# A change to a kernel

A Trainium2 kernel in Tile for eight cores. Each change is traced through the code before it is run; then its result is given, and at the end why.

## The inputs

From the reference program:

~~~python
D_MODEL = 1024
BATCH = 1
SEQ = 256
DEPTH = 2
CHUNK = 64
Q_BLOCK = 128
EPS = 1e-6
A_HEADS = 8
A_NOPE = 64
A_ROPE = 32
A_VDIM = 64
A_QLORA = 256
A_KVLORA = 128
ROPE_THETA = 10000.0
B_HEADS = 4
B_DIM = 64
POOL_WINDOWS = (2, 4, 8, 16)
POOL_CH = 64
A_WIDTH = A_HEADS * A_VDIM
B_WIDTH = B_HEADS * B_DIM
C_WIDTH = len(POOL_WINDOWS) * POOL_CH
D_MIX = A_WIDTH + B_WIDTH + C_WIDTH
A_IN = A_QLORA + A_KVLORA + A_ROPE
B_IN = 3 * B_WIDTH
D_IN = A_IN + B_IN + C_WIDTH
N_GROUPS = 4
EXPERTS_PER_GROUP = 8
TOP_K_INNER = 2
D_EXPERT = 256
kernel_name = 'hybrid_mla_stickbreak_pool_hmoe'
_drawn_inputs = setup_float32
def setup_float32(seed: int = 0) -> dict:
    key = jax.random.key(0)
    ks = jax.random.split(key, 20)
    L, D = DEPTH, D_MODEL
    def nrm(k, shape, fan_in):
        return jax.random.normal(k, shape, jnp.float32) * (fan_in ** -0.5)
    def gain(k, shape):
        return 1.0 + 0.02 * jax.random.normal(k, shape, jnp.float32)
    return {
        'x': jax.random.normal(ks[0], (BATCH, SEQ, D), jnp.float32),
        'norm1_g': gain(ks[1], (L, D)),
        'w_in': nrm(ks[2], (L, D, D_IN), D),
        'q_norm_g': gain(ks[3], (L, A_QLORA)),
        'w_uq': nrm(ks[4], (L, A_QLORA, A_HEADS * (A_NOPE + A_ROPE)), A_QLORA),
        'kv_norm_g': gain(ks[5], (L, A_KVLORA)),
        'w_ukv': nrm(ks[6], (L, A_KVLORA, A_HEADS * (A_NOPE + A_VDIM)), A_KVLORA),
        'pool_w': nrm(ks[7], (L, len(POOL_WINDOWS), POOL_CH, POOL_CH), POOL_CH),
        'pool_scale': gain(ks[8], (L, C_WIDTH)),
        'w_out': nrm(ks[9], (L, D_MIX, D), D_MIX),
        'norm2_g': gain(ks[10], (L, D)),
        'w_group': nrm(ks[11], (L, D, N_GROUPS), D),
        'b_group': 0.01 * jax.random.normal(ks[12], (L, N_GROUPS), jnp.float32),
        'w_expert': nrm(ks[13], (L, D, N_GROUPS * EXPERTS_PER_GROUP), D),
        'b_expert': 0.01 * jax.random.normal(ks[14], (L, N_GROUPS * EXPERTS_PER_GROUP), jnp.float32),
        'w_gate': nrm(ks[15], (L, N_GROUPS, EXPERTS_PER_GROUP, D, D_EXPERT), D),
        'w_up': nrm(ks[16], (L, N_GROUPS, EXPERTS_PER_GROUP, D, D_EXPERT), D),
        'w_down': nrm(ks[17], (L, N_GROUPS, EXPERTS_PER_GROUP, D_EXPERT, D), D_EXPERT),
        'final_g': gain(ks[18], (D,)),
    }
def setup_float32(seed=0):
    import zlib
    import numpy as np
    out = dict(_drawn_inputs(seed))
    spreads = {}
    factors = {'q_norm_g': 8.0, 'kv_norm_g': 2.823, 'b_group': 3.026, 'final_g': 8.481, 'b_expert': 3.218}
    for name, (base, spread) in spreads.items():
        noise = np.random.default_rng([zlib.crc32(name.encode()), seed]).standard_normal(out[name].shape)
        drawn = base * np.exp(spread * noise) if base else spread * noise
        out[name] = __import__('jax').numpy.asarray(drawn.astype(out[name].dtype))
    for name, factor in factors.items():
        out[name] = (out[name] * factor).astype(out[name].dtype)
    return out
def setup_inputs():
    return {k: jnp.asarray(v).astype(jnp.bfloat16) for k, v in setup_float32(0).items()}
~~~

## The kernel

This version passes the check below. Parts that the changes do not touch are left out, as marked.

~~~python
import numpy as np
import concourse.bass as bass
from concourse import mybir
BF = mybir.dt.bfloat16
F16 = mybir.dt.float16
F32 = mybir.dt.float32
U16 = mybir.dt.uint16
ALU = mybir.AluOpType
ACT = mybir.ActivationFunctionType
AX = mybir.AxisListType
ALLC = ("core_a", "core_b", "hbm")
G8 = [list(range(8))]
# ... lines 13 to 28 left out
for _n, _w in (("ident", 128), ("nident", 128), ("ident_big", 128), ("mneg", 128), ("lneg", 128), ("neg8", 128),
               ("utri", 128), ("ones", 128), ("iota1", 32)):
# ... lines 31 to 33 left out
def _consts():
# ... lines 35 to 41 left out
    put("ident_big", BIG * (p == c))
    put("mneg", -BIG * (p >= c))
# ... lines 44 to 46 left out
    put("ones", 1.0)
# ... lines 48 to 50 left out
    for g, w in enumerate((2, 4, 8, 16)):
# ... lines 52 to 72 left out
def kernel(tc, ins, outs):
    nc = tc.nc
    a16, es_np, wm_np, f32_np, mk_np = _consts()
    cc_d = nc.inline_tensor(np.concatenate([a16.view(np.uint16), f32_np.view(np.uint16)], 1), name="cc")
# ... lines 77 to 80 left out
    idb_d = nc.inline_tensor(np.eye(128).astype(ml_dtypes.bfloat16), name="idb")
# ... lines 82 to 84 left out
    with tc.sbuf_pool(name="cst", bufs=1) as cp, tc.sbuf_pool(name="wk", bufs=1) as wk, tc.sbuf_pool(name="wp", bufs=6) as wp, \
            tc.psum_pool(name="psa", bufs=5) as ppa, tc.psum_pool(name="psb", bufs=3) as ppb, \
            tc.manual_schedule(engines={mybir.EngineType.PE, mybir.EngineType.Activation, mybir.EngineType.DVE, mybir.EngineType.SP}):
        def ps(shape=(128, 512), dt=F32):
            return ppa.tile(list(shape), dt, tag="psa", name="psa")
        def psB(shape=(128, 512), dt=F32):
# ... lines 91 to 96 stand in the diff
        c16 = cct[:, 0:C16_W].bitcast(F16)
        cf = cct[:, C16_W:C16_W + 520].bitcast(F32)
        es = cp.tile([32, 1024], F16, name="es")
# ... lines 100 to 115 stand in the diff
        epst = {}
        for key, v in (("1", EPS), ("k", EPS * EPS), ("q", 96 * EPS * EPS), ("1024", 1024 * EPS)):
            epst[key] = cp.tile([128, 1], F32, name=f"eps{key}")
            nc.gpsimd.memset(epst[key][:], v)
        def keep_warm(n, after=None):
            pw_ = psB()
# ... lines 122 to 131 stand in the diff
        wr = [cp.tile([128, 36], BF, name=f"wr{l}") for l in range(2)]
        wrf = [cp.tile([128, 36], F32, name=f"wrf{l}") for l in range(2)]
        pw = [cp.tile([64, 32], BF, name=f"pw{l}") for l in range(2)]
        bias = cp.tile([128, 2, 36], BF, name="bias")
        wgu = [[None] * 4 for l in range(2)]
        wd = [cp.tile([128, 4, 2, 1024], BF, name=f"wd{l}") for l in range(2)]
        gbc = cp.tile([128, 128], BF, name="gbc")
        wmt = cp.tile([128, 384], F16, name="wmt")
        qk = [cp.tile([98, 2, 256], (F32, F16)[l], name=f"qk{l}") for l in range(2)]
        bulk = []
        def bdma(o, i):
            d = nc.sync.dma_start(out=o, in_=i)
            n = len(bulk)
            if n >= 4:
                tc.add_manual_dep(d.ins, bulk[n - 4].name, SYNC, reason="bulk pacing")
            bulk.append(d.ins)
        def gate(n, behind):
# ... lines 149 to 159 stand in the diff
                         (wA[l][:, :, 512:576], w[:, :, bass.ds(hb * 64 + 672, 64)]),
                         (wA[l][:, :, 576:608], w[:, :, bass.ds(pid * 32 + 928, 32)]),
                         (wA[l][:, :, 608:672], w[:, :, bass.ds(hb * 64 + 1184, 64)])):
                if l == 0:
                    nc.sync.dma_start(out=a, in_=b)
                else:
                    bdma(a, b)
        def load_small(l, eng):
            eng.dma_start(out=wuq[l][:, :, 0:96], in_=ins["w_uq"][l].rearrange("(k p) c -> p k c", p=128))
            eng.dma_start(out=wukv[l][:], in_=ins["w_ukv"][l])
        def swaps(l):
            e = (nc.gpsimd, nc.vector)[l]
            e.tensor_copy(wA[l][:, :, 416:432], wA[l][:, :, 400:416])
            e.tensor_copy(wA[l][:, :, 432:448], wA[l][:, :, 384:400])
            e.tensor_copy(wuq[l][:, :, 96:112], wuq[l][:, :, 80:96])
            e.tensor_copy(wuq[l][:, :, 112:128], wuq[l][:, :, 64:80])
        def load_small2(l, eng, eng2):
            nc.sync.dma_start(out=pw[l][:], in_=ins["pool_w"][l, bass.ds(hb, 1), :, bass.ds((pid % 2) * 32, 32)].rearrange("a c d -> (a c) d"))
            o = ins["w_out"][l]
# ... lines 179 to 181 left out
            eng2.dma_start(out=wr[l][:, 0:32], in_=ins["w_expert"][l])
            eng2.dma_start(out=wr[l][:, 32:36], in_=ins["w_group"][l])
        def load_moe(l):
            for e in range(4):
                wgu[l][e] = wp.tile([128, 8, 512], BF, tag="wgu", name=f"wgu{l}{e}")
                for hh in range(2):
                    ks = slice(hh * 4, hh * 4 + 4)
                    bdma(wgu[l][e][:, ks, 0:256], ins["w_gate"][l, 0, e].rearrange("(k p) f -> p k f", p=128)[:, ks])
                    bdma(wgu[l][e][:, ks, 256:512], ins["w_up"][l, 0, e].rearrange("(k p) f -> p k f", p=128)[:, ks])
            for e in range(4):
                for f in range(2):
                    bdma(wd[l][:, e, f], ins["w_down"][l, 0, e, f * 128:f * 128 + 128, :])
        R_G2, R_GQ, R_GK, R_FIN, R_PS = 0, 16, 20, 22, 30
        pq_ = nc.gpsimd.dma_start
        pq_(out=rowsq[0:4, :], in_=ins["q_norm_g"].rearrange("l (k p) -> (l k) p", p=128))
        pq_(out=rowsq[4:6, :], in_=ins["kv_norm_g"].rearrange("l (k p) -> (l k) p", p=128))
        pq_(out=qk[0][96:98], in_=mk_d[:, :, :])
        pq_(out=rows2[0:16, :], in_=ins["norm2_g"].rearrange("l (k p) -> (l k) p", p=128))
        pq_(out=rows2[30:32, 0:32], in_=ins["pool_scale"][:, :])
# ... lines 201 to 204 left out
        nc.sync.dma_start(out=wmt[:], in_=wm_d[bass.ds(hb, 1)].rearrange("a p c -> (a p) c"))
        load_small2(0, nc.sync, nc.gpsimd)
        nc.sync.dma_start(out=xsl[:], in_=x[0, :, bass.ds(nc.sync.snap(pid * 128), 128)].rearrange("(t p) d -> p t d", p=128))
        pq_(out=bias[:, :, 0:32], in_=ins["b_expert"][:, :].unsqueeze(0).broadcast_to([128, 2, 32]))
        pq_(out=bias[:, :, 32:36], in_=ins["b_group"][:, :].unsqueeze(0).broadcast_to([128, 2, 4]))
# ... lines 210 to 215 left out
        nc.sync.dma_start(out=gbc[:], in_=ins["final_g"][bass.ds(nc.sync.snap(pid * 128), 128)].unsqueeze(0).broadcast_to([128, 128]))
        load_moe(1)
        def C(n, rows=128):
            return c16[0:rows, C16[n][0]:C16[n][1]]
        gp = ps((128, 1024), BF)
        nc.tensor.transpose(gp[:, 0:16], rows1[:], idb[0:16, 0:16])
        g1c = cp.tile([128, 16], F32, name="g1c")
        nc.vector.tensor_copy(g1c[:], gp[:, 0:16])
        def act(o, i, f, **kw):
            return nc.scalar.activation(o, i, f, **kw)
        def rsq(o, i, key, scale=1.0, n=128):
            act(o, i, ACT.Ln, bias=epst[key][0:n, :], scale=scale)
            return act(o, o, ACT.Exp, scale=-0.5)
        xg = cp.tile([128, 8, 256], F16, name="xg0")
        x_all = cp.tile([128, 8, 2, 128], F16, name="x_all")
# ... lines 231 to 252 stand in the diff
        gsl = cp.tile([128, 4], F32, name="gsl")
        def prep_gains():
            gp2 = psB((128, 1024), BF)
            nc.tensor.transpose(gp2[:, 0:32], rows2[:], idb[0:32, 0:32])
            nc.vector.tensor_copy(gcol[:], gp2[:, 0:32])
        def prep_late(l):
            if l == 0:
                nc.vector.tensor_scalar_mul(g2x[:], gcol[:, R_G2:R_G2 + 16], 32.0)
                nc.vector.tensor_copy(gsl[:, 0:1], g1c[:, bass.ds(pid_v + 8, 1)])
                nc.vector.tensor_copy(gsl[:, 1:2], gcol[:, bass.ds(pid_v + R_G2, 1)])
                nc.vector.tensor_copy(gsl[:, 2:3], gcol[:, bass.ds(pid_v + (R_G2 + 8), 1)])
            nc.vector.tensor_scalar(wrf[l][:], wr[l][:], gsl[:, 1 + l:2 + l], 32.0, ALU.mult, ALU.mult)
# ... lines 265 to 278 stand in the diff
                inc = cc.remote_dma_broadcast_einops(dst, src, remote_sem=recv, **{how: pat})
                cc.wait_inc(recv, inc, acquire=[dst])
        ones1 = onesf[:, 0:1]
# ... lines 282 to 288 stand in the diff
            dge = wk.tile([128, 2, 128], BF, name="dge")
            dgef = dge[:].rearrange("p t c -> p (t c)")
            rbc = wk.tile([128, 256], F32, name="rbc")
            rt_tok = wk.tile([128, 2], F32, name="rt_tok")
            csr = wk.tile([64, 256], F32, name="csr")
            def norms():
                for t in range(2):
                    nc.vector.tensor_scalar_mul(dg[:, t, :], idb[:], ssq[:, t:t + 1])
                nc.gpsimd.tensor_copy(dge[:], dg[:])
                pr_ = psB()
                nc.tensor.matmul(pr_[:, 0:256], onesf[:], dg[:].rearrange("p t c -> p (t c)"), start=True, stop=True)
                rsq(rbc[:], pr_[:, 0:256], "1", scale=1.0 / 1024)
                nc.gpsimd.tensor_tensor(csr[:], cf[0:64, 0:256], rbc[0:64, :], ALU.mult)
                rsq(rt_tok[:], ssq[:], "1", scale=1.0 / 1024)
            def proj(c0, parts, p=None):
                p = ps() if p is None else p
                n = 8 * len(parts)
                i = 0
                for xx in parts:
                    for k in range(8):
# ... lines 309 to 386 stand in the diff
            nc.tensor.matmul(sc[:, 128:384], qTl[:, 128:256], kTl[:, 0:256], start=True, stop=True)
            sT = ps()
            nc.tensor.matmul(sT[:, 0:256], kTl[:, 0:128], qTl[:, 0:256], start=True, stop=False, skip_group_check=True)
            nc.tensor.matmul(sT[:, 256:384], kTl[:, 128:256], qTl[:, 128:256], start=False, stop=False, skip_group_check=True)
            ez = wk.tile([128, 384], F32, name="ez")
            lz = wk.tile([128, 384], F32, name="lz")
            sp = wk.tile([128, 384], F16, name="sp")
            az = wk.tile([128, 384], F16, name="az")
            act(ez[:], z[:, 0:384], ACT.Exp, scale=0.125)
            nc.vector.tensor_scalar_min(ez[:], ez[:], float(2.0 ** 60))
            act(lz[:], ez[:], ACT.Ln, bias=1.0)
            mx = wk.tile([128, 2], F32, name="mx")
            dgm = wk.tile([128, 2, 128], BF, name="dgm")
            for t in range(2):
                a, b = ((0, 128), (128, 384))[t]
# ... lines 402 to 429 stand in the diff
            nc.tensor.matmul(z[:, 128:256], C("neg8"), sp[:, 256:384], start=False, stop=True, skip_group_check=True)
            act(az[:], z[:, 0:384], ACT.Exp, scale=0.125)
            pd = psB()
            nc.tensor.matmul(pd[0:64, 0:256], vu[:, 0, 32:96], wmt[:, 0:256], start=True, stop=False)
            nc.tensor.matmul(pd[0:64, 128:256], vu[:, 1, 32:96], wmt[:, 256:384], start=False, stop=True)
            dT = wk.tile([64, 256], F16, name="dT")
            nc.vector.tensor_copy(dT[:], pd[0:64, 0:256])
            mixed = wk.tile([128, 256], F16, name="mixed")
            pya = ps()
            nc.tensor.matmul(pya[:, 0:256], va[:, 0, :], pT[:, 0:256], start=True, stop=False)
            nc.tensor.matmul(pya[:, 128:256], va[:, 1, :], pT[:, 256:384], start=False, stop=True)
            if l == 0:
                prep_gains()
            pyc = psB()
            nc.tensor.matmul(pyc[0:32, 0:256], pw[l][:], dT[:], start=True, stop=True)
            pyb = psB()
            nc.tensor.matmul(pyb[0:32, 0:256], vu[:, 0, 0:32], az[:, 0:256], start=True, stop=False)
            last = nc.tensor.matmul(pyb[0:32, 128:256], vu[:, 1, 0:32], az[:, 256:384], start=False, stop=True)
            keep_warm(8, last)
            den = wk.tile([64, 256], F32, name="den")
            act(den[:], pya[64:128, 0:256], ACT.Ln)
            act(den[:], den[:], ACT.Exp, scale=-1.0)
            nc.vector.tensor_tensor(mixed[0:64, :], pya[0:64, 0:256], den[:], ALU.mult)
            nc.vector.tensor_scalar_mul(mixed[96:128, :], pyc[0:32, 0:256], gcol[0:32, R_PS + l:R_PS + l + 1])
            nc.vector.tensor_copy(mixed[64:96, :], pyb[0:32, 0:256])
            gather(every[:], mixed[:], "R p f -> S p R f")
            if l == 0:
                tpx = ps((128, 1024), BF)
                for t in range(2):
                    nc.tensor.transpose(tpx[:, t * 128:t * 128 + 128], xsl[:, t, :], idb[:])
                nc.vector.tensor_copy(xres[0][:], tpx[:, 0:256])
                nc.scalar.copy(xr16[0][:], tpx[:, 0:256])
            prep_late(l)
            pT2 = ps()
# ... lines 464 to 468 left out
            nc.vector.tensor_tensor(xn[:], pT2[:, 0:256], xcur[:], ALU.add)
            sqx = wk.tile([128, 256], BF, name="sqx")
            act(sqx[:], xn[:], ACT.Square)
            plg = ps()
# ... lines 473 to 478 left out
            gather(lg_all[:], lgs[:], "R p f -> S p R f")
            pK = psB()
            for t in range(2):
                for r in range(8):
                    nc.tensor.matmul(pK[:, t * 128:t * 128 + 128], every[:, r, t * 128:t * 128 + 128], wo[l][:, r, :], start=(r == 0), stop=False)
                last = nc.tensor.matmul(pK[:, t * 128:t * 128 + 128], xr16[l][:, t * 128:t * 128 + 128], C("ident"), start=False, stop=True)
            keep_warm(14, last)
            xk = wk.tile([128, 2, 128], F16, name="xk")
            nc.scalar.copy(xk[:].rearrange("p t d -> p (t d)"), pK[:, 0:256])
            gather(x_all[:].rearrange("p r t d -> p r (t d)"), xk[:].rearrange("p t d -> p (t d)"), "R p f -> S p R f")
            ls = wk.tile([128, 2, 37], F32, name="ls")
            rt = wk.tile([128, 2], F32, name="rt")
            m = nc.vector.tensor_reduce(rt[:], lg_all[:, :, 36:74:37].rearrange("p r c -> p c r"), AX.X, ALU.add)
            if l == 0:
                gate(20, m)
            rsq(rt[:], rt[:], "1024")
            nc.vector.tensor_reduce(ls[:].rearrange("p t c -> p (t c)"), lg_all[:].rearrange("p r c -> p c r"), AX.X, ALU.add)
# ... lines 496 to 500 left out
            for t in range(2):
                nc.vector.scalar_tensor_tensor(lg[:, t, :], ls[:, t, 0:36], rt[:, t:t + 1], bias[:, l, :], ALU.mult, ALU.add)
            nc.vector.tensor_reduce(gm[:], lg[:, :, 32:36], AX.X, ALU.max)
            for t in range(2):
                nc.vector.tensor_scalar(pen[:, t, :], lg[:, t, 32:36], gm[:, t:t + 1], -1e30, ALU.is_lt, ALU.mult)
            nc.vector.tensor_tensor(elm[:].rearrange("p t (g e) -> p t g e", g=4), lg[:, :, 0:32].rearrange("p t (g e) -> p t g e", g=4),
                                    pen[:].unsqueeze(3).broadcast_to([128, 2, 4, 8]), ALU.add)
            for t in range(2):
                nc.vector.max(top[:, t, :], elm[:, t, :])
            sel = wk.tile([128, 2, 32], F16, name="sel")
            nc.vector.tensor_tensor(sel[:], elm[:], top[:, :, 1:2].broadcast_to([128, 2, 32]), ALU.is_ge)
# ... lines 512 to 514 left out
            nc.tensor.matmul(pc[:, 32:64], C("ones"), sel[:, 0, :], start=False, stop=True)
# ... lines 516 to 532 left out
            tl = nc.scalar.preload_act_table_set("silu_and_others")
            ts = wk.tile([128, 8, 128], F16, name="ts")
            for h in range(2):
# ... lines 536 to 542 left out
                if h == 0:
                    nc.vector.tensor_tensor(ts[:, 0:4, :], pg[:].rearrange("p (r s) -> p r s", r=4),
                                            gs4.unsqueeze(2).broadcast_to([128, 4, 128]), ALU.mult)
                else:
                    for rr in range(4):
                        act(ts[:, 4 + rr, :], pg[:, rr * 128:rr * 128 + 128], ACT.Copy, scale=gs4[:, rr:rr + 1])
            wsum = wk.tile([128, 2], F32, name="wsum")
            nc.vector.scalar_tensor_tensor(wsum[:], e2[:], 1.0, gs[:], ALU.add, ALU.mult)
            nc.vector.reciprocal(wsum[:], wsum[:])
            cmb = wk.tile([128, 2, 32], F32, name="cmb")
            for t in range(2):
                nc.vector.scalar_tensor_tensor(cmb[:, t, :], ee[:, t, :], wsum[:, t:t + 1], sel[:, t, :], ALU.mult, ALU.mult)
            slr = wk.tile([128, 2, 6], BF, name="slr")
            for t in range(2):
                nc.vector.tensor_copy(slr[:, t, 2:6], cmb[:, t, bass.ds(pid_v * 4, 4)])
            nc.vector.tensor_copy(slr[:, :, 0], rt[:])
            nc.vector.tensor_tensor(slr[:, :, 1], rt[:], slr[:, :, 0], ALU.subtract)
            psl = psB()
            for t in range(2):
                nc.tensor.matmul(psl[:, 0:6], P[:, t].rearrange("p e s -> p (e s)"), slr[:, t, :], start=(t == 0), stop=(t == 1))
            pgu = ps()
            for k in range(8):
                for e in range(4):
                    last_gu = nc.tensor.matmul(pgu[32 * e:32 * e + 32, :], ts[:, k, 32 * e:32 * e + 32], wgu[l][e][:, k, :], start=(k == 0), stop=(k == 7),
                                     tile_position=(0, 32 * e))
            rslot = wk.tile([128, 2], F32, name="rslot")
            nc.vector.tensor_copy(rslot[:, 1:2], psl[:, 0:1])
            nc.vector.tensor_tensor(rslot[:, 0:1], rslot[:, 1:2], psl[:, 1:2], ALU.add)
            cslot = wk.tile([128, 1], F32, name="cslot")
            for e in range(4):
                nc.vector.tensor_tensor(cslot[32 * e:32 * e + 32, :], rslot[32 * e:32 * e + 32, 0:1], psl[32 * e:32 * e + 32, 2 + e:3 + e], ALU.mult)
            pp2 = psB((128, 1024), F16)
            for t in range(2):
                tt = nc.tensor.transpose(pp2[0:32, t * 128:t * 128 + 128], pos[:, t, :], C("ident"))
            posT = wk.tile([32, 256], F16, name="posT")
            nc.vector.tensor_copy(posT[:], pp2[0:32, 0:256])
            sil = wk.tile([128, 256], F32, name="sil")
            si = act(sil[:], pgu[:, 0:256], ACT.Silu, scale=rslot[:, 0:1])
            tl = nc.scalar.preload_act_table_set("natural_log_exp_and_others")
            hid = wk.tile([128, 256], F16, name="hid")
            nc.vector.scalar_tensor_tensor(hid[:], pgu[:, 256:512], cslot[:], sil[:], ALU.mult, ALU.mult)
            def scat(r2, after=None):
                pb = psB()
                for rr in range(2):
                    r = 2 * r2 + rr
                    mm = nc.tensor.matmul(pb[:, rr * 256:rr * 256 + 256], es[:, r * 128:r * 128 + 128], posT[:], start=True, stop=True)
                nc.vector.tensor_scalar(PT[:, 2 * r2:2 * r2 + 2, :].rearrange("p r t -> p (r t)"), pb[:], cf[:, 256:257], None, ALU.is_equal)
            scat(0)
            ph = ps((128, 1024), F16)
            for f in range(2):
                nc.tensor.transpose(ph[:, f * 128:f * 128 + 128], hid[:, f * 128:f * 128 + 128], C("ident"))
            hT = wk.tile([128, 2, 128], F16, name="hT")
            nc.vector.tensor_copy(hT[:].rearrange("p f s -> p (f s)"), ph[:, 0:256])
            ysl = wk.tile([128, 8, 128], F16, name="ysl")
            for hh in range(2):
                py = ps()
                for f in range(2):
                    for e in range(4):
                        last_dn = nc.tensor.matmul(py[32 * e:32 * e + 32, :], hT[:, f, 32 * e:32 * e + 32], wd[l][:, e, f, hh * 512:hh * 512 + 512],
                                         start=(f == 0), stop=(f == 1), tile_position=(0, 32 * e))
# ... lines 603 to 605 left out
                else:
                    nc.scalar.copy(dst, py[:])
            gather(rec[:], ysl[:], "R p S f -> S p R f", how="rearrange")
            for r2 in range(1, 4):
                scat(r2, last_dn)
            keep_warm(4, last_dn)
            if l == 0:
                swaps(1)
            pay = wk.tile([128, 256], F16, name="pay")
            s2 = wk.tile([128, 2], F32, name="s2")
            pxx = ps()
            if l == 0:
                for r in range(8):
                    m = nc.tensor.matmul(pxx[:, 0:256], rec[:, r, :], PT[:, r, :], start=(r == 0), stop=(r == 7))
                    if r == 0:
                        gate(38, m)
# ... lines 622 to 628 stand in the diff
                for t in range(2):
# ... lines 630 to 636 stand in the diff
                    for r in range(8):
                        nc.tensor.matmul(pxx[:, t * 128:t * 128 + 128], PT[:, r, t * 128:t * 128 + 128], rec[:, r, :], start=(r == 0), stop=(r == 7))
                xf = wk.tile([128, 256], F32, name="xf")
                for t in range(2):
                    tsl = slice(t * 128, t * 128 + 128)
# ... lines 642 to 649 stand in the diff
                gate(41, m)
            hi = nxt[:]
        rf = wk.tile([128, 2], F32, name="rf")
        rsq(rf[:], ssq[:], "1", scale=1.0 / 1024)
        ob = xt
        for t in range(2):
            src = nxt[:, :, t * 128:t * 128 + 128]
            dst = ob[:, t, :].rearrange("p (r d) -> p r d", r=8)
            if t == 0:
                nc.vector.tensor_scalar_mul(dst, src, rf[:, t:t + 1])
            else:
                act(dst, src, ACT.Copy, scale=rf[:, t:t + 1])
            (nc.sync, nc.scalar)[t].dma_start(out=out[0, t * 128:t * 128 + 128, :], in_=ob[:, t, :])
~~~

## The check

Each version is built for the chip and then run in the instruction-level simulator with its race detector on. The run must end, and the outputs must be finite and agree with the reference within bounds. A version can fail by a data race, a semaphore race, a deadlock, NaN or inf, wrong values, a read of memory that it has not written, or a refusal by the build. The simulator fills memory that was never written with NaN and refuses most reads of bytes that still belong to an earlier tile. Tile gives a tile its slot at its first write; tiles of one tag take their slots in the order in which the code first writes them, while other ready work may be reordered; a deadlock over slots is found when the kernel is built. The race detector takes semaphore waits and drains, with what follows from them, as order. Queue order serves between TensorE's matmuls and transposes, except in the row-tile case below; on another engine it does not order a compute instruction's write after an earlier compute instruction's read, whatever the distance. It also counts as data races, when nothing orders them, two engines on one PSUM bank and 32-partition quadrant, reads included; two matmuls from different row tiles of one tiling mode into one bank and quadrant; and two Pool instructions in which different Q7 cores both read or both write the same 16 partitions, the cores being counted from each operand's start partition. A wait on an engine's compute instruction covers its earlier compute instructions. Most reads of SBUF or PSUM bytes last written under another tensor's name are refused, padding included.

## Change 1, to the kernel above

~~~diff
--- before.py
+++ after.py
@@ -91,6 +91,7 @@
             return ppb.tile(list(shape), dt, tag="psb", name="psb")
         x = ins["x"]
         xt = cp.tile([128, 2, 1024], BF, name="xt")
+        xo = cp.tile([32, 1024], BF, name="xo")
         xsl = cp.tile([128, 2, 128], BF, name="xsl")
         idb = cp.tile([128, 128], BF, name="idb")
         cct = cp.tile([128, C16_W + 520], U16, name="cct")
@@ -100,16 +101,25 @@
         rows1 = cp.tile([16, 128], BF, name="rows1")
         rows2 = cp.tile([32, 128], BF, name="rows2")
         rowsq = cp.tile([8, 128], BF, name="rowsq")
+        wA = [cp.tile([128, 8, 672], BF, name=f"wA{l}") for l in range(2)]
+        pid = nc.sync.partition_id()
+        nc.scalar.dma_start(out=idb[:], in_=idb_d[:, :])
+        nc.scalar.dma_start(out=rows1[:], in_=ins["norm1_g"].rearrange("l (k p) -> (l k) p", p=128))
+        nc.sync.dma_start(out=xo[:], in_=x[0, bass.ds(nc.sync.snap(pid * 32), 32), :])
+        w0 = ins["w_in"][0].rearrange("(k p) c -> p k c", p=128)
+        nc.sync.dma_start(out=wA[0][:, :, 256:416], in_=w0[:, :, 256:416])
+        nc.sync.dma_start(out=wA[0][:, :, 0:256], in_=w0[:, :, 0:256])
         for t in range(2):
             nc.sync.dma_start(out=xt[:, t, :], in_=x[0, t * 128:(t + 1) * 128, :])
-        nc.scalar.dma_start(out=idb[:], in_=idb_d[:, :])
-        nc.scalar.dma_start(out=rows1[:], in_=ins["norm1_g"].rearrange("l (k p) -> (l k) p", p=128))
         nc.scalar.preload_act_table_set("natural_log_exp_and_others")
         warm = cp.tile([128, 512], BF, name="warm")
         nc.vector.memset(warm[:], 0.0)
         onesf = cp.tile([128, 128], F32, name="onesf")
         ec = cp.tile([128, 2, 128], BF, name="ec")
         nc.vector.memset(onesf[:], 1.0)
+        inv1 = cp.tile([128, 2, 128], F32, name="inv1")
+        nc.gpsimd.memset(inv1[:, 0], 1.0 / 128)
+        nc.gpsimd.memset(inv1[:, 1], 1.0 / 256)
         nc.gpsimd.memset(ec[:, 0], EPS * 8 / 1024)
         nc.gpsimd.memset(ec[:, 1], EPS * 16 / 1024)
         nc.gpsimd.memset(rows2[:], 0.0)
@@ -122,10 +132,8 @@
             for i in range(n):
                 m = nc.tensor.matmul(pw_[:], warm[:, 0:128], warm[:], start=True, stop=True)
         keep_warm(7)
-        pid = nc.sync.partition_id()
         pid_v = nc.vector.partition_id()
         hb = nc.sync.snap(pid // 2)
-        wA = [cp.tile([128, 8, 672], BF, name=f"wA{l}") for l in range(2)]
         wuq = [cp.tile([128, 2, 128], BF, name=f"wuq{l}") for l in range(2)]
         wukv = [cp.tile([128, 128], BF, name=f"wukv{l}") for l in range(2)]
         wo = [cp.tile([128, 8, 128], BF, name=f"wo{l}") for l in range(2)]
@@ -149,11 +157,8 @@
             tc.add_manual_dep(bulk[n], behind.ins.name, SYNC, reason="bulk pacing behind an exchange")
         def load_attn(l):
             w = ins["w_in"][l].rearrange("(k p) c -> p k c", p=128)
-            q = nc.sync.dma_start if l == 0 else bdma
-            q(out=wA[l][:, :, 256:416], in_=w[:, :, 256:416]) if l == 0 else q(wA[l][:, :, 256:416], w[:, :, 256:416])
-            if l == 0:
-                nc.sync.dma_start(out=wA[l][:, :, 0:256], in_=w[:, :, 0:256])
-            else:
+            if l == 1:
+                bdma(wA[l][:, :, 256:416], w[:, :, 256:416])
                 bdma(wA[l][:, 0:4, 0:256], w[:, 0:4, 0:256])
                 bdma(wA[l][:, 4:8, 0:256], w[:, 4:8, 0:256])
             for a, b in ((wA[l][:, :, 448:512], w[:, :, bass.ds(hb * 64 + 416, 64)]),
@@ -231,22 +236,24 @@
         nxt = cp.tile([128, 8, 256], F16, name="nxt")
         ssq_all = cp.tile([128, 8, 2], F32, name="ssq_all")
         PT = cp.tile([128, 8, 256], F16, name="PT")
-        xl = x_all[:].rearrange("p r t d -> p r (t d)")
         ssq = wk.tile([128, 2], F32, name="ssq")
         junk = PT[:, 0:4, :].rearrange("p r t -> p (r t)")
-        act(junk, xt[:, 0, :], ACT.Square, accum_out=ssq[:, 0:1])
-        for k2 in range(4):
-            tp = ps((128, 1024), BF)
-            for t in range(2):
+        def load_x():
+            for k2 in range(4):
+                tp = ps((128, 1024), BF)
+                for t in range(2):
+                    for kk in range(2):
+                        k = 2 * k2 + kk
+                        nc.tensor.transpose(tp[:, kk * 256 + t * 128:kk * 256 + t * 128 + 128], xt[:, t, k * 128:(k + 1) * 128], idb[:])
                 for kk in range(2):
                     k = 2 * k2 + kk
-                    nc.tensor.transpose(tp[:, kk * 256 + t * 128:kk * 256 + t * 128 + 128], xt[:, t, k * 128:(k + 1) * 128], idb[:])
-            for kk in range(2):
-                k = 2 * k2 + kk
-                src = tp[:, kk * 256:kk * 256 + 256]
-                act(xg[:, k, :], src, ACT.Copy, scale=g1c[:, k:k + 1])
-                nc.vector.scalar_tensor_tensor(xl[:, k, :], src, g1c[:, k:k + 1], xg[:, k, :], ALU.mult, ALU.subtract)
-        act(junk, xt[:, 1, :], ACT.Square, accum_out=ssq[:, 1:2])
+                    src = tp[:, kk * 256:kk * 256 + 256]
+                    if k2 in (0, 3):
+                        act(xg[:, k, :], src, ACT.Copy, scale=g1c[:, k:k + 1])
+                    else:
+                        nc.vector.tensor_scalar_mul(xg[:, k, :], src, g1c[:, k:k + 1])
+            for t in range(2):
+                act(junk, xt[:, t, :], ACT.Square, accum_out=ssq[:, t:t + 1])
         gcol = cp.tile([128, 32], F32, name="gcol")
         gcq = cp.tile([128, 8], F32, name="gcq")
         g2x = cp.tile([128, 16], F32, name="g2x")
@@ -265,14 +272,17 @@
         def prep_gq():
             gq_p = psB((128, 1024), BF)
             nc.tensor.transpose(gq_p[:, 0:6], rowsq[0:6, :], idb[0:6, 0:6])
-            nc.vector.tensor_copy(gcq[:, 0:6], gq_p[:, 0:6])
+            nc.vector.tensor_scalar_mul(gcq[:, 0:4], gq_p[:, 0:4], 96 ** -0.5)
+            nc.vector.tensor_copy(gcq[:, 4:6], gq_p[:, 4:6])
         xres = [cp.tile([128, 256], F32, name=f"xres{i}") for i in range(2)]
         xr16 = [cp.tile([128, 256], F16, name="xr16")] * 2
         every = cp.tile([128, 8, 256], F16, name="every")
         lg_all = cp.tile([128, 8, 74], F32, name="lg_all")
         rec = cp.tile([128, 8, 128], F16, name="rec")
         va = cp.tile([128, 2, 128], F16, name="va")
+        lat = cp.tile([128, 8, 32], F16, name="lat")
         nc.gpsimd.memset(va[:], 1.0)
+        nc.gpsimd.memset(lat[:], 0.0)
         def gather(dst, src, pat, how="repeat"):
             with tc.collective(replica_groups=G8, shared_outs=[dst], sems=1) as cc:
                 (recv,) = cc.sems
@@ -282,7 +292,8 @@
         onesbb = cp.tile([128, 128], BF, name="onesbb")
         onesb = onesbb[:, 0:1]
         nc.gpsimd.memset(onesbb[:], 1.0)
-        hi, lo = xg, xl
+        hi = xg
+        lat_all = x_all[:].rearrange("p r t d -> p r (t d)")
         xcur = xres[0]
         for l in range(2):
             dg = wk.tile([128, 2, 128], F32, name="dg")
@@ -309,78 +320,145 @@
                         nc.tensor.matmul(p[:, 0:256], wA[l][:, k, c0:c0 + 128], xx[:, k, :], start=(i == 0), stop=(i == n - 1))
                         i += 1
                 return p
-            both = (hi, lo) if l == 0 else (hi,)
             qkl = qk[l]
             ch = wk.tile([128, 3, 256], F16, name="ch")
-            cl = wk.tile([128, 3, 256], F16, name="cl")
             sq = wk.tile([128, 3, 256], F16, name="sq")
             def latent(p, c):
                 g = gcq[:, 4 + l:5 + l] if c == 2 else gcq[:, 2 * l + c:2 * l + c + 1]
                 nc.vector.tensor_scalar_mul(ch[:, c, :], p[:, 0:256], g)
                 act(sq[:, c, :], p[:, 0:256], ACT.Square, scale=0.25)
-                if l == 0:
-                    nc.vector.scalar_tensor_tensor(cl[:, c, :], p[:, 0:256], g, ch[:, c, :], ALU.mult, ALU.subtract)
-            cparts = (ch, cl) if l == 0 else (ch,)
-            if l == 0:
-                tl = [ps() for _ in range(3)]
-                cols = (256, 0, 128)
+            one = (hi,)
+            if l == 0:
+                xoT = wk.tile([128, 8, 32], F32, name="xoT")
+                xop = wk.tile([128, 2, 8, 32], F16, name="xop")
+                sqo = wk.tile([128, 8, 32], BF, name="sqo")
+                tpo = psB((128, 1024), BF)
                 for k in range(8):
-                    for j in range(3):
-                        nc.tensor.matmul(tl[j][:, 0:256], wA[l][:, k, cols[j]:cols[j] + 128], hi[:, k, :], start=(k == 0), stop=False)
+                    nc.tensor.transpose(tpo[:, k * 32:k * 32 + 32], xo[:, k * 128:k * 128 + 128], idb[0:32, 0:32])
+                tpv = tpo[:, 0:256].rearrange("p (k t) -> p k t", k=8)
+                nc.vector.tensor_tensor(xoT[:], tpv, g1c[:, 0:8].unsqueeze(2).broadcast_to([128, 8, 32]), ALU.mult)
+                act(sqo[:], tpv, ACT.Square)
+                nc.vector.tensor_copy(xop[:, 0], xoT[:])
+                nc.vector.tensor_tensor(xop[:, 1], xoT[:], xop[:, 0], ALU.subtract)
                 prep_gq()
-                for j, c in ((0, 2), (1, 0), (2, 1)):
+                cols = (256, 0, 128, 384)
+                pl = psB()
+                for j in range(4):
                     for k in range(8):
-                        nc.tensor.matmul(tl[j][:, 0:256], wA[l][:, k, cols[j]:cols[j] + 128], lo[:, k, :], start=False, stop=(k == 7))
-                    if j == 1:
-                        norms()
-                    latent(tl[j], c)
+                        nc.tensor.matmul(pl[:, j * 64:j * 64 + 64], wA[l][:, k, cols[j]:cols[j] + 128], xop[:, :, k, :], start=(k == 0), stop=(k == 7))
+                px = psB()
+                for k in range(8):
+                    nc.tensor.matmul(px[:, 0:32], onesbb[:], sqo[:, k, :], start=(k == 0), stop=(k == 7))
+                r1 = wk.tile([128, 32], F32, name="r1")
+                rsq(r1[:], px[:, 0:32], "1", scale=1.0 / 1024)
+                load_x()
+                plv = pl[:, 0:256].rearrange("p (j h t) -> p j h t", j=4, h=2)
+                ca = wk.tile([128, 4, 32], F32, name="ca")
+                cb = wk.tile([128, 4, 32], F32, name="cb")
+                nc.vector.tensor_copy(ca[:], plv[:, :, 0, :])
+                nc.vector.tensor_tensor(ca[:], plv[:, :, 1, :], ca[:], ALU.add)
+                nc.vector.tensor_tensor(ca[:], ca[:], r1[:].unsqueeze(1).broadcast_to([128, 4, 32]), ALU.mult)
+                nc.vector.tensor_tensor(cb[:], ca[:], ca[:], ALU.mult)
+                pr2 = psB()
+                nc.tensor.matmul(pr2[:, 0:32], inv1[:, 0], cb[:, 0, :], start=True, stop=True)
+                nc.tensor.matmul(pr2[:, 32:64], inv1[:, 1], cb[:, 1, :], start=True, stop=False)
+                nc.tensor.matmul(pr2[:, 32:64], inv1[:, 1], cb[:, 2, :], start=False, stop=True)
+                kr_t = wk.tile([64, 32], F32, name="kr_t")
+                nc.vector.tensor_tensor(kr_t[:], ca[0:64, 3, :], cf[0:64, bass.ds(nc.vector.snap(pid_v * 32), 32)], ALU.mult)
+                kr_f = wk.tile([32, 32], F32, name="kr_f")
+                nc.vector.tensor_tensor(kr_f[:], kr_t[0:32, :], kr_t[32:64, :], ALU.add)
+                nc.vector.tensor_copy(lat[0:32, 6, :], kr_f[:])
+                nc.vector.tensor_tensor(lat[0:32, 7, :], kr_f[:], lat[0:32, 6, :], ALU.subtract)
+                r2 = wk.tile([128, 2, 32], F32, name="r2")
+                rsq(r2[:].rearrange("p j t -> p (j t)"), pr2[:, 0:64], "1")
+                nc.vector.tensor_tensor(ca[:, 1:3, :], ca[:, 1:3, :], gcq[:, 0:2].unsqueeze(2).broadcast_to([128, 2, 32]), ALU.mult)
+                nc.vector.tensor_scalar_mul(ca[:, 0, :], ca[:, 0, :], gcq[:, 4:5])
+                nc.vector.tensor_tensor(ca[:, 0, :], ca[:, 0, :], r2[:, 0, :], ALU.mult)
+                nc.vector.tensor_tensor(ca[:, 1:3, :], ca[:, 1:3, :], r2[:, 1:2, :].broadcast_to([128, 2, 32]), ALU.mult)
+                nc.vector.tensor_copy(lat[:, 0:3, :], ca[:, 0:3, :])
+                nc.vector.tensor_tensor(lat[:, 3:6, :], ca[:, 0:3, :], lat[:, 0:3, :], ALU.subtract)
+                gather(lat_all, lat[:].rearrange("p j t -> p (j t)"), "R p f -> S p R f")
+                norms()
             else:
-                p = proj(256, both)
+                p = proj(256, one)
                 norms()
                 latent(p, 2)
-                p = proj(0, both)
+                p = proj(0, one)
                 latent(p, 0)
-                p = proj(128, both)
+                p = proj(128, one)
                 latent(p, 1)
-            np_ = len(cparts)
-            pkb = ps()
-            nc.tensor.matmul(pkb[0:64, 0:256], C("ones")[:, 0:64], sq[:, 2, :], start=True, stop=False)
-            nc.tensor.matmul(pkb[0:64, 0:256], ec[:, 0, 0:64], dgef, start=False, stop=True)
-            pk = psB()
-            for i, cc_ in enumerate(cparts):
-                nc.tensor.matmul(pk[0:64, 0:256], wukv[l][:, 0:64], cc_[:, 2, :], start=(i == 0), stop=(i == np_ - 1))
-            rkb = wk.tile([64, 256], F32, name="rkb")
-            rsq(rkb[:], pkb[0:64, 0:256], "k", scale=0.125, n=64)
-            nc.vector.tensor_tensor(qkl[0:64, 1, :], pk[0:64, 0:256], rkb[:], ALU.mult)
-            p4 = proj(384, both)
             bqk = wk.tile([128, 2, 256], F16, name="bqk")
-            tmpk = wk.tile([64, 256], F32, name="tmpk")
-            nc.vector.tensor_tensor(bqk[64:128, 0, :], p4[64:128, 0:256], rbc[64:128, :], ALU.mult)
-            nc.vector.tensor_tensor(tmpk[:], p4[0:64, 0:256], csr[:], ALU.mult)
-            nc.vector.tensor_tensor(qkl[64:96, 1, :], tmpk[0:32, :], tmpk[32:64, :], ALU.add)
-            pqb = ps()
-            for c in range(2):
-                nc.tensor.matmul(pqb[:, 0:256], C("ones"), sq[:, c, :], start=(c == 0), stop=False)
-            nc.tensor.matmul(pqb[:, 0:256], ec[:, 1, :], dgef, start=False, stop=True)
-            pq = ps()
-            for c in range(2):
-                for i, cc_ in enumerate(cparts):
-                    nc.tensor.matmul(pq[:, 0:256], wuq[l][:, c, :], cc_[:, c, :], start=(c == 0 and i == 0), stop=(c == 1 and i == np_ - 1))
-            rqb = wk.tile([128, 256], F32, name="rqb")
-            rsq(rqb[:], pqb[:, 0:256], "q", scale=6.0)
-            tmpq = wk.tile([128, 256], F32, name="tmpq")
+            z = psB()
+            def stick_scores():
+                nc.tensor.matmul(z[:, 0:256], bqk[64:128, 1, 0:128], bqk[64:128, 0, 0:256], start=True, stop=False, skip_group_check=True)
+                nc.tensor.matmul(z[:, 256:384], bqk[64:128, 1, 128:256], bqk[64:128, 0, 128:256], start=False, stop=False, skip_group_check=True)
+                nc.tensor.matmul(z[:, 0:128], C("ident_big"), C("mneg"), start=False, stop=False, skip_group_check=True)
+                nc.tensor.matmul(z[:, 256:384], C("ident_big"), C("mneg"), start=False, stop=True, skip_group_check=True)
+            vu = wk.tile([128, 2, 96], F16, name="vu")
+            def proj_vu():
+                pvu = psB()
+                for t in range(2):
+                    for k in range(8):
+                        nc.tensor.matmul(pvu[:, t * 96:t * 96 + 96], hi[:, k, t * 128:t * 128 + 128], wA[l][:, k, 576:672],
+                                         start=(k == 0), stop=(k == 7))
+                for t in range(2):
+                    act(vu[:, t, :], pvu[:, t * 96:t * 96 + 96], ACT.Copy, scale=rt_tok[:, t:t + 1])
             csq = wk.tile([128, 256], F32, name="csq")
-            nc.vector.tensor_tensor(csq[64:128, :], cf[64:128, 0:256], pq[64:128, 0:256], ALU.mult)
-            nc.vector.tensor_tensor(qkl[0:64, 0, :], pq[0:64, 0:256], rqb[0:64, :], ALU.mult)
-            nc.vector.tensor_tensor(tmpq[64:128, :], csq[64:128, :], rqb[64:128, :], ALU.mult)
-            nc.vector.tensor_tensor(qkl[64:96, 0, :], tmpq[64:96, :], tmpq[96:128, :], ALU.add)
-            p5 = proj(512, (hi,), psB())
-            nc.vector.tensor_tensor(bqk[64:128, 1, :], p5[0:64, 0:256], rbc[0:64, :], ALU.mult)
-            z = psB()
-            nc.tensor.matmul(z[:, 0:256], bqk[64:128, 1, 0:128], bqk[64:128, 0, 0:256], start=True, stop=False, skip_group_check=True)
-            nc.tensor.matmul(z[:, 256:384], bqk[64:128, 1, 128:256], bqk[64:128, 0, 128:256], start=False, stop=False, skip_group_check=True)
-            nc.tensor.matmul(z[:, 0:128], C("ident_big"), C("mneg"), start=False, stop=False, skip_group_check=True)
-            nc.tensor.matmul(z[:, 256:384], C("ident_big"), C("mneg"), start=False, stop=True, skip_group_check=True)
+            if l == 0:
+                p4 = proj(384, one)
+                nc.vector.tensor_tensor(bqk[64:128, 0, :], p4[64:128, 0:256], rbc[64:128, :], ALU.mult)
+                p5 = proj(512, one)
+                nc.vector.tensor_tensor(bqk[64:128, 1, :], p5[0:64, 0:256], rbc[0:64, :], ALU.mult)
+                stick_scores()
+                proj_vu()
+                la = lat_all.rearrange("p r (j t) -> p r j t", j=8)
+                pq = ps()
+                for i, (c, j) in enumerate(((0, 1), (1, 2), (0, 4), (1, 5))):
+                    nc.tensor.matmul(pq[:, 0:256], wuq[l][:, c, :], la[:, :, j, :], start=(i == 0), stop=(i == 3))
+                pk = ps()
+                for j in range(2):
+                    nc.tensor.matmul(pk[0:64, 0:256], wukv[l][:, 0:64], la[:, :, 3 * j, :], start=(j == 0), stop=(j == 1))
+                pv = ps()
+                for t in range(2):
+                    for e in range(4):
+                        nc.tensor.matmul(pv[32 * e:32 * e + 32, t * 64:t * 64 + 64], la[:, 4 * t + e, 0, :], wukv[l][:, 64:128], start=True, stop=True,
+                                         tile_position=(0, 32 * e))
+                nc.vector.tensor_tensor(qkl[64:96, 1, :].rearrange("p (r t) -> p r t", r=8), la[0:32, :, 6, :], la[0:32, :, 7, :], ALU.add)
+                nc.vector.tensor_tensor(csq[64:128, :], pq[64:128, 0:256], cf[64:128, 0:256], ALU.mult)
+                nc.scalar.copy(qkl[0:64, 1, :], pk[0:64, 0:256])
+                nc.vector.tensor_tensor(qkl[64:96, 0, :], csq[64:96, :], csq[96:128, :], ALU.add)
+                nc.scalar.copy(qkl[0:64, 0, :], pq[0:64, 0:256])
+            else:
+                pkb = ps()
+                nc.tensor.matmul(pkb[0:64, 0:256], C("ones")[:, 0:64], sq[:, 2, :], start=True, stop=False)
+                nc.tensor.matmul(pkb[0:64, 0:256], ec[:, 0, 0:64], dgef, start=False, stop=True)
+                pk = psB()
+                nc.tensor.matmul(pk[0:64, 0:256], wukv[l][:, 0:64], ch[:, 2, :], start=True, stop=True)
+                rkb = wk.tile([64, 256], F32, name="rkb")
+                rsq(rkb[:], pkb[0:64, 0:256], "k", scale=0.125, n=64)
+                nc.vector.tensor_tensor(qkl[0:64, 1, :], pk[0:64, 0:256], rkb[:], ALU.mult)
+                p4 = proj(384, one)
+                tmpk = wk.tile([64, 256], F32, name="tmpk")
+                nc.vector.tensor_tensor(bqk[64:128, 0, :], p4[64:128, 0:256], rbc[64:128, :], ALU.mult)
+                nc.vector.tensor_tensor(tmpk[:], p4[0:64, 0:256], csr[:], ALU.mult)
+                nc.vector.tensor_tensor(qkl[64:96, 1, :], tmpk[0:32, :], tmpk[32:64, :], ALU.add)
+                pqb = ps()
+                for c in range(2):
+                    nc.tensor.matmul(pqb[:, 0:256], C("ones"), sq[:, c, :], start=(c == 0), stop=False)
+                nc.tensor.matmul(pqb[:, 0:256], ec[:, 1, :], dgef, start=False, stop=True)
+                pq = ps()
+                for c in range(2):
+                    nc.tensor.matmul(pq[:, 0:256], wuq[l][:, c, :], ch[:, c, :], start=(c == 0), stop=(c == 1))
+                rqb = wk.tile([128, 256], F32, name="rqb")
+                rsq(rqb[:], pqb[:, 0:256], "k", scale=0.0625)
+                tmpq = wk.tile([128, 256], F32, name="tmpq")
+                nc.vector.tensor_tensor(csq[64:128, :], cf[64:128, 0:256], pq[64:128, 0:256], ALU.mult)
+                nc.vector.tensor_tensor(qkl[0:64, 0, :], pq[0:64, 0:256], rqb[0:64, :], ALU.mult)
+                nc.vector.tensor_tensor(tmpq[64:128, :], csq[64:128, :], rqb[64:128, :], ALU.mult)
+                nc.vector.tensor_tensor(qkl[64:96, 0, :], tmpq[64:96, :], tmpq[96:128, :], ALU.add)
+                p5 = proj(512, one, psB())
+                nc.vector.tensor_tensor(bqk[64:128, 1, :], p5[0:64, 0:256], rbc[0:64, :], ALU.mult)
+                stick_scores()
             qTl, kTl = qkl[:, 0, :], qkl[:, 1, :]
             sc = ps()
             nc.tensor.matmul(sc[:, 0:128], qTl[:, 0:128], kTl[:, 0:128], start=True, stop=True)
@@ -402,28 +480,23 @@
                 nc.vector.tensor_reduce(mx[:, t:t + 1], sc[:, a:b], AX.X, ALU.max)
                 nc.vector.tensor_scalar_mul(dgm[:, t, :], C("nident"), mx[:, t:t + 1])
             dgmf = dgm[:].rearrange("p t c -> p (t c)")
-            pv = ps()
-            for t in range(2):
-                nc.tensor.matmul(pv[:, 128 + t:129 + t], sq[:, 2, t * 128:t * 128 + 128], C("ones")[:, 0:1], start=True, stop=False)
-                nc.tensor.matmul(pv[:, 128 + t:129 + t], dge[:, t, :], ec[:, 0, 0:1], start=False, stop=True)
-                for i, cc_ in enumerate(cparts):
-                    nc.tensor.matmul(pv[:, t * 64:t * 64 + 64], cc_[:, 2, t * 128:t * 128 + 128], wukv[l][:, 64:128], start=(i == 0), stop=(i == np_ - 1))
-            rk = wk.tile([128, 2], F32, name="rk")
-            rsq(rk[:], pv[:, 128:130], "k", scale=0.125)
-            vu = wk.tile([128, 2, 96], F16, name="vu")
-            pvu = psB()
-            for t in range(2):
-                for k in range(8):
-                    nc.tensor.matmul(pvu[:, t * 96:t * 96 + 96], hi[:, k, t * 128:t * 128 + 128], wA[l][:, k, 576:672],
-                                     start=(k == 0), stop=(k == 7))
-            for t in range(2):
-                nc.vector.tensor_scalar_mul(va[:, t, 0:64], pv[:, t * 64:t * 64 + 64], rk[:, t:t + 1])
+            if l == 0:
+                nc.vector.tensor_copy(va[:, :, 0:64], pv[:, 0:128].rearrange("p (t d) -> p t d", t=2))
+            else:
+                pv = ps()
+                for t in range(2):
+                    nc.tensor.matmul(pv[:, 128 + t:129 + t], sq[:, 2, t * 128:t * 128 + 128], C("ones")[:, 0:1], start=True, stop=False)
+                    nc.tensor.matmul(pv[:, 128 + t:129 + t], dge[:, t, :], ec[:, 0, 0:1], start=False, stop=True)
+                    nc.tensor.matmul(pv[:, t * 64:t * 64 + 64], ch[:, 2, t * 128:t * 128 + 128], wukv[l][:, 64:128], start=True, stop=True)
+                rk = wk.tile([128, 2], F32, name="rk")
+                rsq(rk[:], pv[:, 128:130], "k", scale=0.125)
+                proj_vu()
+                for t in range(2):
+                    nc.vector.tensor_scalar_mul(va[:, t, 0:64], pv[:, t * 64:t * 64 + 64], rk[:, t:t + 1])
             nc.tensor.matmul(sT[:, 0:256], onesbb[:], dgmf, start=False, stop=False, skip_group_check=True)
             nc.tensor.matmul(sT[:, 256:384], onesbb[:], dgmf[:, 128:256], start=False, stop=True, skip_group_check=True)
             pT = wk.tile([128, 384], F16, name="pT")
             act(pT[:], sT[:, 0:384], ACT.Exp)
-            for t in range(2):
-                act(vu[:, t, :], pvu[:, t * 96:t * 96 + 96], ACT.Copy, scale=rt_tok[:, t:t + 1])
             nc.vector.scalar_tensor_tensor(sp[:], z[:, 0:384], 0.125, lz[:], ALU.mult, ALU.max)
             nc.tensor.matmul(z[:, 0:256], C("lneg"), sp[:, 0:256], start=False, stop=False, skip_group_check=True)
             nc.tensor.matmul(z[:, 256:384], C("lneg"), sp[:, 256:384], start=False, stop=False, skip_group_check=True)
@@ -622,7 +695,6 @@
                 xm = xres[0]
                 nc.vector.tensor_tensor(xm[:], pxx[:, 0:256], xn[:], ALU.add)
                 nc.vector.tensor_scalar_mul(pay[:], xm[:], gsl[:, 0:1])
-                gather(nxt[:], pay[:], "R p f -> S p R f")
                 sqy = wk.tile([128, 256], BF, name="sqy")
                 act(sqy[:], xm[:], ACT.Square)
                 pq2 = ps()
@@ -630,7 +702,6 @@
                     nc.tensor.matmul(pq2[:, t:t + 1], sqy[:, t * 128:t * 128 + 128], onesb, start=True, stop=True)
                 nc.vector.tensor_copy(s2[:], pq2[:, 0:2])
                 nc.scalar.copy(xr16[1][:], xm[:])
-                keep_warm(7)
                 xcur = xm
             else:
                 for t in range(2):
@@ -642,8 +713,14 @@
                     nc.vector.tensor_tensor(xf[:, tsl], pxx[:, tsl], xk[:, t, :], ALU.add)
                     nc.vector.tensor_tensor(pay[:, tsl], xf[:, tsl], gbc[:], ALU.mult)
                     act(junk[:, 0:128], xf[:, tsl], ACT.Square, accum_out=s2[:, t:t + 1])
-                gather(nxt[:], pay[:], "R p f -> S p R f")
-            gather(ssq_all[:], s2[:], "R p f -> S p R f")
+            with tc.collective(replica_groups=G8, shared_outs=[nxt[:], ssq_all[:]], sems=2) as cc:
+                c1, c2 = cc.sems
+                i1 = cc.remote_dma_broadcast_einops(nxt[:], pay[:], remote_sem=c1, repeat="R p f -> S p R f")
+                i2 = cc.remote_dma_broadcast_einops(ssq_all[:], s2[:], remote_sem=c2, repeat="R p f -> S p R f")
+                cc.wait_inc(c1, i1, acquire=[nxt[:]])
+                cc.wait_inc(c2, i2, acquire=[ssq_all[:]])
+            if l == 0:
+                keep_warm(7)
             ssq = wk.tile([128, 2], F32, name="ssq")
             m = nc.vector.tensor_reduce(ssq[:], ssq_all[:].rearrange("p r t -> p t r"), AX.X, ALU.add)
             if l == 0:
~~~

### Trace

1. The diff in order.
 - New `xo` [32,1024] BF; `wA`, `pid` and some loads move up; `inv1` F32 is added.
 - `load_attn` drops two layer-0 loads.
 - The load loop becomes `load_x`, without `xl`; `prep_gq` scales four columns.
 - New `lat` and its memset; `lat_all` views `x_all`.
 - Layer 0 computes latents for 32 tokens per core and gathers them; layer 1 keeps one part.
 - `stick_scores` and `proj_vu` become helpers; `pv` and `va` split by layer.
 - The `nxt` and `ssq_all` exchanges share one collective; `keep_warm(7)` moves.

2. Is every byte of `wA[0]` still loaded? `w0` fills 256:416 and 0:256 before `load_attn`. For `l == 0` the tuple loop still fills 448:512, 512:576, 576:608 and 608:672. Columns 416:448 come from `swaps(0)`, whose call is not printed; the old `proj(384, both)` needed those columns too. For `l == 1` the three `bdma` calls keep their number and order, so `gate(20)`, `gate(38)` and `gate(41)` name the same entries.

3. Token slices. Core pid loads rows pid*32 to pid*32+31. For k=0, 3, 7 the transposes take `xo[:, 0:128]`, `[384:512]`, `[896:1024]` and write `tpo[:, 0:32]`, `[96:128]`, `[224:256]`: 2-byte elements, even counts, aligned starts. `xoT` is x*g1 in F32, `xop` its F16 high and low halves; `sqo` squares the raw x, as the first norm needs. DVE and ACT both read `tpo`, and Tile orders two engines on one bank of a tensor.

4. `pl`: j=0..3 write columns 0:64, 64:128, 128:192, 192:256 of one bank. Does the start of j=1 wipe j=0? The Trainium skill's PSUM page says the first-matmul flag clears bits over bank and quadrants, not data. Group j has finished its k=7 before j+1 starts, so no open sum is lost. `pr2` likewise closes columns 0:32 before 32:64 opens, and its second matmul there has `start=False` with set bits, so it adds. The moving operand `xop[:, :, k, :]` is 2x32 = 64 elements, matching 64 output columns; `la[:, :, j, :]` is 8x32 = 256, matching `pq[:, 0:256]`. Counts agree; whether the builder wants equal ranks is not printed.

5. Arithmetic. `ca` adds both halves and multiplies by `r1`. `inv1[:, 0]` at 1/128 averages the 128 kv rows; `inv1[:, 1]` at 1/256 averages the q rows over two matmuls. `rsq(..., "1")` adds EPS, the direct latent norm. `gcq[:, 0:4]` carries 96**-0.5 for q. In layer 1, the old scale 6.0 with 96*EPS*EPS is 96 times 0.0625 with EPS*EPS, exactly key "k". The factor moved from `rqb` to `ch`, and `sq` still squares raw `p`, so nothing is scaled twice. Layer 0 reads gcq columns 0, 1 and 4; layer 1 reads 2, 3 and 5.

6. Rope. Rows 0:64 of j=3 are columns 384:448, key and swapped key. They are multiplied by `cf[0:64, pid*32 ...]`, last slice 224:256, inside the 260-float view. `kr_f` adds rows 0:32 and 32:64: two SBUF inputs in different quadrants, the case the VectorE page warns can hang a later instruction; Tile inserts the waits for it.

7. Are unwritten bytes gathered from `lat`? Slots 0:3 and 3:6 get all 128 rows; slots 6 and 7 get rows 0:32, the rest zero from `nc.gpsimd.memset(lat[:], 0.0)`. The source is 8*32 = 256 per partition; the destination `[128, 8, 256]` matches.

8. Can a peer overwrite `x_all` while `la` is read? The next write there is the `xk` gather. A core sends `xk` only after the `every` gather, which needs every core's `mixed`. `mixed` depends on `pya`, hence `va` from `pv` and `pT` from `pq`, `pk` and `qkl`; together these cover every read of `la`. That chain closes it across cores. Nothing now writes `x_all` locally before the first gather.

9. `pv`: for t=0, e=0..3 use ranks 0..3, and t=1 ranks 4..7, to partitions 32e and columns t*64, so token t*128+32e lands on its own partition. All have row tile 0 with different column tiles, so no row-tile clash. Only the high half feeds V; that is F16 rounding.

10. Slots of `psb` (3), in layer 0: `pw_`, `tpo`, `gq_p`, `pl`, `px`, `pr2`, `pr_`, `z`, `pvu`, `pd`. `pl` needs `pw_` gone, which has no reader. `px` needs `tpo`, whose readers precede it. `pr2` needs `gq_p`, read by DVE in `prep_gq`. `pr_` needs `px`, read by ACT for `r1`. `z` stays to `az`, with two slots cycling. For `psa` (5): `gp` and four `tp`, then `p4`, `p5`, `pq`, `pk`, `pv`; `sc` takes the slot of `p4`, read into `bqk`; `sT` that of `p5`; `pya` that of `pk`, read before `sc`. No cycle.

11. Engine order. ACT does `r1`, the `load_x` copies and squares, then `r2`. DVE does its `load_x` share before `ca`; PE transposes before `pr2`. `r2` waits on `pr2`, which waits on `cb`, which waits on nothing later. `norms` follows the gather, but each core sends before it reaches that, so any Pool wait there is met. `ssq` is written in `load_x`, ahead of `norms`. `proj_vu` follows `rt_tok` in both layers; `vu` is scaled before `pT`, while PE issues `pvu` before the last `sT` matmuls.

12. Shared collective. `c1` counts only the `nxt` broadcast, `c2` only `ssq_all`; each wait acquires its own buffer, so one increment cannot satisfy the other. `pay` and `s2` are both written above in both branches. `keep_warm(7)` after it only uses `warm` and a `psb` slot.

13. Left-over names: `lo`, `xl`, `cl`, `both`, `cparts`, `np_` have no printed reader. `ch` and `sq` are not written or read in layer 0. `rsq(r2...)` writes the tile `r2`, whose name is later rebound by the scatter loop after its last use. Growth is a few KiB, with `cl` removed.

14. Weighing. No fault was followed to a failure. The riskiest new access is the gather into `x_all` and its reuse by `xk`; the `every` exchange closes it. Residual doubt lies in builder acceptance of 3-D moving operands and the two-output collective, and in layer-0 F16 rounding of `p4`. The forecast is a pass.

Verdict before the run: it passes the check (chance of passing: 77 in 100).

### Result

The version passed the check.

## Why change 1 passed

A near version read memory that it had not written, or went out of bounds:

~~~text
concourse.bass_interp.WorkerFailure: Worker process crashed during simulation: 1 (exit code 1), 6 (exit code 1), 7 (exit code 1)
Worker 1 raised RuntimeError: Attempt to read data for sbuf tensor lat_304 (id: 71) accessed memory that's partially uninitialized
(The other workers' errors are in this exception's `raised`, and on stderr.)
~~~

From that version to this one:

~~~diff
--- before.py
+++ after.py
@@ -281,5 +281,7 @@
         rec = cp.tile([128, 8, 128], F16, name="rec")
         va = cp.tile([128, 2, 128], F16, name="va")
+        lat = cp.tile([128, 8, 32], F16, name="lat")
         nc.gpsimd.memset(va[:], 1.0)
+        nc.gpsimd.memset(lat[:], 0.0)
         def gather(dst, src, pat, how="repeat"):
             with tc.collective(replica_groups=G8, shared_outs=[dst], sems=1) as cc:
@@ -292,5 +294,4 @@
         nc.gpsimd.memset(onesbb[:], 1.0)
         hi = xg
-        lat = cp.tile([128, 8, 32], F16, name="lat")
         lat_all = x_all[:].rearrange("p r t d -> p r (t d)")
         xcur = xres[0]
~~~

The likeliest place to break was the latent gather. It sends all of `lat`, `lat[:].rearrange("p j t -> p (j t)")`, 8*32 = 256 elements on each of 128 partitions. Slots 0:3 and 3:6 are written on all 128 partitions, but the rope slots only on rows 0:32, by `nc.vector.tensor_copy(lat[0:32, 6, :], kr_f[:])` and the subtraction into `lat[0:32, 7, :]`. Rows 32:128 of slots 6 and 7 have one writer, `nc.gpsimd.memset(lat[:], 0.0)`.

The near version created `lat` without that memset, and its run stopped with "Attempt to read data for sbuf tensor lat_304 ... partially uninitialized". The two versions differ only in the place of the tile() call and the memset. The message does not name the reading instruction, but the code leaves only the gather: the other reads of `lat`, in the subtractions, take just-written rows.

The deciding rule comes from the checker: most reads of bytes never written are refused, this send's among them. Of slots 6 and 7 the receiver uses only `la[0:32, :, 6, :]` and `la[0:32, :, 7, :]`, so the padding is carried but never computed with.

Tile orders the memset before the later DVE writes and the send, all being accesses to bytes of `lat` that the memset writes.

On a chip. No chip run of this version is shown, and a pass in the simulator leaves that open.

The trace in hindsight. Step 7 decided it: it asks about unwritten bytes, finds slots 6 and 7 written on rows 0:32 only, and closes with the memset, which is what the near version lacked.

Step 10's "`z` stays to `az`, with two slots cycling" holds with 3 `psb` slots, but its list for layer 0 is incomplete: it stops at `pd` and leaves out the tiles after it, among them `gp2` of `prep_gains`, `pyc` and `pyb`. These change no slot conclusion.

Step 10's "`sT` that of `p5`" recounts correctly: `gp`, four `tp`, `p4`, `p5`, `pq`, `pk`, `pv`, `sc`, `sT`, five slots.

Step 2 rested on the unprinted call of `swaps(0)`. The pass settles the doubts of step 14 about builder acceptance of the operands and the two-output collective, and the F16 accuracy on these inputs.

To carry over. When a new exchange sends a whole tile, compare the sent partitions and columns with what the compute lines write; rows that only some slots fill need a write, such as a memset, under the same tile first.
